# A change to a kernel

A Trainium2 kernel in Tile. Each change is traced through the code before it is run; then its result is given, and at the end why.

## The inputs

From the reference program:

~~~python
D_MODEL = 1024
BATCH = 1
SEQ = 512
DEPTH = 1
DEC_BATCH = 8
DEC_SEQ = 4
PAST_LEN = 512
PAGE_SIZE = 128
D_MIX = D_MODEL
H_ATT = 4
ATT_DQ = 64
ATT_KDIM = 2 * ATT_DQ
ATT_DV = D_MIX // 2 // H_ATT
H_ML = 4
ML_DH = D_MIX // 2 // H_ML
FFN_DIM = 2816
NUM_BUCKETS = 32
MAX_DISTANCE = 128
Q_BLOCK = 128
MLSTM_CHUNK = 64
EPS = 1e-6
D_IN = H_ATT * (2 * ATT_KDIM + ATT_DV) + 4 * H_ML * ML_DH + 2 * H_ML
kernel_name = 'hymba_diffattn_mlstm_macaron_step'
_drawn_inputs = setup_inputs
def setup_inputs(seed: int = 0) -> dict:
    key = jax.random.key(seed)
    ks = jax.random.split(key, 24)
    n_pages = PAST_LEN // PAGE_SIZE
    n_used = DEC_BATCH * n_pages
    n_phys = n_used + n_used // 4
    def nrm(k, shape, s):
        return jax.random.normal(k, shape, jnp.float32) * s
    x_prompt = nrm(ks[0], (BATCH, SEQ, D_MODEL), 1.0)
    x_sample = nrm(ks[1], (DEC_BATCH, DEC_SEQ, D_MODEL), 1.0)
    cache_k = nrm(ks[2], (DEPTH, n_phys, PAGE_SIZE, H_ATT, ATT_KDIM), 1.0)
    cache_v = nrm(ks[3], (DEPTH, n_phys, PAGE_SIZE, H_ATT, ATT_DV), 1.0)
    state_C = nrm(ks[4], (DEPTH, DEC_BATCH, H_ML, ML_DH, ML_DH), 0.1)
    state_n = nrm(ks[5], (DEPTH, DEC_BATCH, H_ML, ML_DH), 0.1)
    state_m = nrm(ks[6], (DEPTH, DEC_BATCH, H_ML), 1.0)
    page_table = jax.random.permutation(ks[7], n_phys)[:n_used].reshape(DEC_BATCH, n_pages).astype(jnp.int32)
    rel_bias = nrm(ks[8], (NUM_BUCKETS, H_ATT), 0.5)
    norm_gains = 1.0 + nrm(ks[9], (DEPTH, 6, D_MODEL), 0.05)
    ffn_w_gate = nrm(ks[10], (DEPTH, 2, D_MODEL, FFN_DIM), D_MODEL ** -0.5)
    ffn_w_up = nrm(ks[11], (DEPTH, 2, D_MODEL, FFN_DIM), D_MODEL ** -0.5)
    ffn_w_down = nrm(ks[12], (DEPTH, 2, FFN_DIM, D_MODEL), FFN_DIM ** -0.5)
    w_in = nrm(ks[13], (DEPTH, D_MODEL, D_IN), D_MODEL ** -0.5)
    b_i = nrm(ks[14], (DEPTH, 1, H_ML), 0.1)
    b_f = jnp.linspace(3.0, 6.0, H_ML, dtype=jnp.float32)[None, None, :] + nrm(ks[15], (DEPTH, 1, H_ML), 0.1)
    b_gates = jnp.concatenate([b_i, b_f], axis=1)
    lam_q = nrm(ks[16], (DEPTH, 2, ATT_DQ), 0.1)
    lam_k = nrm(ks[17], (DEPTH, 2, ATT_DQ), 0.1)
    attn_norm = 1.0 + nrm(ks[18], (DEPTH, ATT_DV), 0.05)
    mlstm_norm = 1.0 + nrm(ks[19], (DEPTH, ML_DH), 0.05)
    w_out = nrm(ks[20], (DEPTH, D_MIX, D_MODEL), D_MIX ** -0.5)
    return {'x_prompt': x_prompt, 'x_sample': x_sample, 'cache_k': cache_k, 'cache_v': cache_v,
            'state_C': state_C, 'state_n': state_n, 'state_m': state_m, 'page_table': page_table,
            'rel_bias': rel_bias, 'norm_gains': norm_gains, 'ffn_w_gate': ffn_w_gate, 'ffn_w_up': ffn_w_up,
            'ffn_w_down': ffn_w_down, 'w_in': w_in, 'b_gates': b_gates, 'lam_q': lam_q, 'lam_k': lam_k,
            'attn_norm': attn_norm, 'mlstm_norm': mlstm_norm, 'w_out': w_out}
def setup_inputs(seed=0):
    import zlib
    import numpy as np
    out = dict(_drawn_inputs(seed))
    spreads = {}
    factors = {'lam_q': 8.0, 'lam_k': 15.978, 'mlstm_norm': 2.971, 'attn_norm': 3.76}
    for name, (base, spread) in spreads.items():
        noise = np.random.default_rng([zlib.crc32(name.encode()), seed]).standard_normal(out[name].shape)
        drawn = base * np.exp(spread * noise) if base else spread * noise
        out[name] = __import__('jax').numpy.asarray(drawn.astype(out[name].dtype))
    for name, factor in factors.items():
        out[name] = (out[name] * factor).astype(out[name].dtype)
    return out
~~~

## The kernel

This version passes the check below. Parts that the changes do not touch are left out, as marked.

~~~python
import math
from contextlib import ExitStack
import numpy as np
import concourse.bass as bass
import concourse.tile as tile
from concourse import mybir
from concourse.bass import IndirectOffsetOnAxis
F32 = mybir.dt.float32
F32R = mybir.dt.float32r
I32 = mybir.dt.int32
AF = mybir.ActivationFunctionType
ALU = mybir.AluOpType
AX = mybir.AxisListType
PSUM = bass.MemoryType.PSUM
D = 1024
SEQ = 512
NB = 8
# ... lines 18 to 26 stand in the diff
H = 4
DH = 128
DQ = 64
FFN = 2816
KT = D // 128
KF = FFN // 128
# ... lines 33 to 46 stand in the diff
         "t15 h13 d13 m21 t16 h14 d14 m21 t17 h15 d15 m21 h16 d16 m21 h17 d17 m21 s01")
NQ = 2
AHEAD = 3
NBK = 32
MAXD = 128
# ... lines 52 to 63 left out
        self.cols = {}
        self.parts = []
# ... lines 66 to 68 left out
        self.cols[name] = (self.w, a.shape[0], a.shape[1])
# ... lines 70 to 142 left out
def _take(gen, n):
    for _ in range(n):
        next(gen)
def _run(*gens):
    while gens:
        gens = [g for g in gens if next(g, StopIteration) is not StopIteration]
class _Halves:
    def __init__(self, *tiles):
        self.tiles = tiles
    def __getitem__(self, key):
        p, k, *c = key
        if isinstance(k, slice):
            a, b = k.indices(KT)[:2]
            assert a // WK == (b - 1) // WK
            k, i = slice(a % WK, a % WK + b - a), a // WK
        else:
            k, i = k % WK, k // WK
        return self.tiles[i][(p, k, *c)]
class _Builder:
# ... lines 162 to 166 left out
        self.ctx = ctx
        self.cb, self.cm, self.cs = _constants()
    def cols(self, half):
        return slice(0, HA) if half == 0 else slice(HA, T)
    def hw(self, half):
        return HA if half == 0 else HB
    def load_raw(self, src, cols):
        nk = src.shape[1]
        t = self.raw.tile([128, 8, 256], F32, name="raw")
        self.nc.sync.dma_start(out=t[:, 0:nk, 0:cols], in_=src)
        return t
    def split(self, raw, nk, c0, pool=None, step=WK, into=None, r0=0):
        wh, wl = into or self.w_tiles(pool)
        w = []
        for k0 in range(0, nk, step):
            n = min(step, nk - k0)
            r = slice(r0 + k0, r0 + k0 + n)
            self.parts(raw[:, k0:k0 + n, c0:c0 + 128], wh[:, r], wl[:, r])
            w += [(wh[:, k, :], wl[:, k, :]) for k in range(r.start, r.stop)]
        return w
    def parts(self, src, high, low):
        self.nc.scalar.copy(out=high, in_=src)
        self.nc.vector.tensor_tensor(out=low, in0=src, in1=high.bitcast(F32), op=ALU.subtract)
    def w_tiles(self, pool=None):
        return [(pool or self.wt).tile([128, KT, 128], F32R, name=name) for name in ("wh", "wl")]
    def mm3(self, ps, w, xh, xl, k0, first, last):
        nc = self.nc
        for k, (wh, wl) in enumerate(w):
            st = first and k == 0
            sp = k0 + k == last - 1
            nc.tensor.matmul(ps, lhsT=wh, rhs=xh(k0 + k), start=st, stop=False)
            nc.tensor.matmul(ps, lhsT=wh, rhs=xl(k0 + k), start=False, stop=False)
            self.last_mm = nc.tensor.matmul(ps, lhsT=wl, rhs=xh(k0 + k), start=False, stop=sp).ins
            yield
# ... lines 201 to 203 left out
    def acc_tile(self, half):
        return self.acc.tile([128, 512], F32, name="acc")[:, 0:self.hw(half)]
    def smp_tile(self, half):
        return self.smp.tile([128, 512], F32, name="smp")[:, 0:self.hw(half)]
    def ps_tile(self):
        return self.aux.tile([128, 512], F32, name="aux")
    def table(self):
        self.tc.keep_in_program_order(self.nc.scalar.preload_act_table_set("natural_log_exp_and_others"))
    def rstd_act(self, src, dim, out):
        nc = self.nc
        n = out.shape[0]
        nc.scalar.activation(out=out, in_=src, func=AF.Ln, scale=1.0 / dim, bias=self.eps[0:n, 0:1])
        nc.scalar.activation(out=out, in_=out, func=AF.Exp, scale=-0.5)
    def rstd(self, ss, n, out):
        ps = self.ps_tile()
        self.nc.tensor.matmul(ps[:, 0:n], lhsT=self.ones, rhs=ss, start=True, stop=True)
        self.rstd_act(ps[:, 0:n], D, out)
    def h_tiles(self, half, ffn=False):
# ... lines 222 to 224 left out
    def h_high(self, half, k, gi, hh, xk=None):
        xk = self.X[:, k, self.cols(half)] if xk is None else xk
        self.nc.scalar.activation(out=hh[:, k, :], in_=xk, func=AF.Copy, scale=self.gain[:, gi * KT + k:gi * KT + k + 1])
    def h_low(self, half, k, gi, hh, hl, xk=None):
# ... lines 229 to 231 left out
    def h_sums(self, hs, half):
# ... lines 233 to 235 left out
        for k in range(KT):
            sq = ss if k == 0 else self.tmp.tile([128, HA], F32, name="sq", bufs=3)[:, 0:n]
            nc.scalar.activation(out=sq, in_=self.X[:, k, self.cols(half)], func=AF.Square)
            if k:
                nc.vector.tensor_tensor(out=ss, in0=ss, in1=sq, op=ALU.add)
            yield
        hs[half] = (*hs[half][:2], ss, None)
    def rs(self, hs, half):
        hh, hl, ss, r = hs[half]
        if r is None:
            if hs[1 - half][3] is None:
                self.r = self.rp.tile([128, T], F32, name="r")
            r = self.r[:, self.cols(half)]
            self.rstd(ss, self.hw(half), r)
            hs[half] = (hh, hl, ss, r)
        return r
# ... lines 252 to 264 stand in the diff
        self.last_sq = sq
        if not (first or hold):
            nc.vector.tensor_tensor(out=ss, in0=ss, in1=sq, op=ALU.add)
        self.last_evac = nc.scalar.activation(out=self.yt[half][:, m, :], in_=ps, func=AF.Copy, scale=g).ins
    def bridge_rstd(self, half):
        r = self.tmp.tile([128, HA], F32, name="rpost", bufs=1)[:, 0:self.hw(half)]
        self.rstd(self.ssp[half], self.hw(half), r)
        return r
    def bridge(self, half, r, gi, hs):
        nc = self.nc
        yt = self.yt[half]
        n = self.hw(half)
        hh, hl = self.h_tiles(half, gi == 4)
# ... lines 278 to 290 left out
        hs[half] = (hh, hl)
        _run(self.h_sums(hs, half))
        yield
    def ffn_views(self, li):
        return [self.i[n][0, li].rearrange("(k p) m -> p k m", p=128)
                for n in ("ffn_w_gate", "ffn_w_up", "ffn_w_down")]
    def ffn_first(self, li, between=None, lead=None):
        raws = lead or [self.raw.tile([128, 8, 256], F32, name="raw") for _ in range(2)]
        for sub in range(2):
            cs = slice(sub * 128, sub * 128 + 128)
# ... lines 301 to 309 left out
    def ffn_weights(self, li, first=None, skip=0):
        wg, wu, _ = self.ffn_views(li)
        for mc in range(KF // 2):
            cs = slice(mc * 256, mc * 256 + 256)
# ... lines 314 to 317 left out
            for sub in range(2):
                for r in (rg, ru):
                    if skip:
                        skip -= 1
                    else:
                        yield self.split(r, KT, sub * 128, step=KT)
    def u_tiles(self, li, ctx):
        return ctx.enter_context(self.tc.tile_pool(name="u%d" % li, bufs=1))
    def right_parts(self, gi, place, pool):
        nc = self.nc
        n = place[:, 0:KT]
        def scaled(k0):
            for k in range(k0, k0 + WK):
                nc.vector.scalar_tensor_tensor(out=n[:, k, :], in0=self.X[:, k, :],
                                               scalar=self.minus[:, gi * KT + k:gi * KT + k + 1], in1=self.r,
                                               op0=ALU.mult, op1=ALU.mult)
# ... lines 334 to 425 stand in the diff
        for u in range(PLAIN, KF, 2):
# ... lines 427 to 432 stand in the diff
                if u == PLAIN:
                    next(making, None)
                    if p == 5:
                        loaded = raws(u + 2)
                if p == 5:
                    plus(s3, g0, u0)
                    plus(u0, u0, u1)
                elif p == 6:
                    plus(u0, u0, g0)
                elif p == 3:
                    plus(u0, u0, g1)
                src = {1: g0, 2: g1, 4: u1, 7: s3}.get(p, u0)
                w = [x.rearrange("p (k a) m -> p k (a m)", a=2) for x in self.w_tiles()]
                self.parts(src, *w)
                for r in range(2):
                    if p == 1:
                        a.append(self.acc.tile([128, 512], F32, name="acc")[:, 0:HALF])
# ... lines 450 to 456 stand in the diff
                        x = uu[:, r, C0]
                        plus(x, ps, p1[:, r])
                        nc.scalar.activation(out=x, in_=x, func=AF.Silu, scale=-1.0)
                    elif p == 7:
                        plus(uu[:, r, C1], ps, p5[:, r])
                    elif p == 3:
                        x = u2[:, r]
                        plus(x, ps, x)
                        nc.scalar.activation(out=x, in_=x, func=AF.Silu, scale=-1.0)
                    elif p == 4:
                        x = uu[:, r, C0]
                        nc.vector.tensor_tensor(out=x, in0=ps, in1=x, op=ALU.mult)
                    if u == PLAIN:
                        next(beside, None)
# ... lines 471 to 489 stand in the diff
                nc.vector.tensor_tensor(out=sg, in0=pg, in1=self.rs(hs, half), op=ALU.mult)
                if early:
                    t = self.tmp.tile([128, HA], F32, name="sqe")[:, 0:n]
                    nc.scalar.activation(out=t, in_=sg, func=AF.Exp, scale=-1.0)
                    nc.scalar.activation(out=t, in_=t, func=AF.Ln, bias=1.0)
                    nc.scalar.activation(out=t, in_=t, func=AF.Exp, scale=-1.0)
# ... lines 496 to 499 left out
            def upper_out(pu, m, half):
                sg = sgs.pop((m, half))
                uu = self.tmp.tile([128, HA], F32, name="sqe")[:, 0:self.hw(half)]
# ... lines 503 to 520 left out
            if not lead:
                first = [self.mmh(p, x, hs, 0) for p, x in zip((pg, pu, pn), w)]
# ... lines 523 to 539 left out
            _run(second[2])
            pn = self.ps_tile()[:, 0:HA]
            self.rs(hs, 1)
            _run(self.mmh(pn, w, hs, 0))
            gate_out(ps[0], 0, 1)
            upper_out(ps[1], 0, 1)
            gate_out(ps[2], 1, 1)
            upper_out(pn, 1, 0)
            upper(1, 1, w)
            if lead:
                _run(lead)
# ... lines 551 to 559 stand in the diff
            def raws(m):
                if m == PLAIN:
                    g = place[:, KT:2 * OWN].rearrange("p k t -> p (k t)")[:, 0:2048].rearrange("p (k m) -> p k m", k=KT)
                else:
                    g = self.raw.tile([128, 8, 256], F32, name="raw")
                u = self.X.tiles[1].rearrange("p k t -> p (k t)")[:, 0:2048].rearrange("p (k m) -> p k m", k=KT)
                if (m - PLAIN) % 4 == 0:
                    u = small.tile([128, 8, 256], F32, name="rawx")
                for r, w in zip((g, u), views):
# ... lines 569 to 572 left out
            ahead, last = 2, len(jobs) - 3
            done, w = 0, None
            for i, (f, m, half) in enumerate(jobs[:last]):
                if i % 4 == 0:
                    w = {gate: weight(), upper: weight()}
                if i == 0:
                    first = raws(PLAIN)
                f(m, half, w[f])
                upto = max(0, steps * (i + 1 - ahead) // (last - ahead))
                for _ in range(done, upto):
                    next(making)
                done = upto
            def beside():
# ... lines 586 to 686 stand in the diff
        def steps():
            r = self.bridge_rstd(0)
            yield
            yield from self.bridge(0, r, gi, hs)
            ws[1].append(next(weights))
            with self.tc.issue_after(self.last_evac):
                ws[1].extend(next(weights) for _ in range(take - 1))
            yield
            with self.tc.issue_after(self.last_mm):
                r = self.bridge_rstd(1)
            _run(self.bridge(1, r, gi, hs))
            yield
        return hs, ws, steps()
    def memory(self):
        nc, tc, ec = self.nc, self.tc, self.ctx.enter_context
        self.per = ec(tc.tile_pool(name="per", bufs=1))
        self.h8 = ec(tc.tile_pool(name="h8", bufs=4))
        self.raw = ec(tc.tile_pool(name="raw", bufs=2))
        self.wt = ec(tc.tile_pool(name="wt", bufs=3))
        self.tmp = ec(tc.tile_pool(name="tmp", bufs=2))
        self.rp = ec(tc.tile_pool(name="rp", bufs=1))
        self.acc = ec(tc.tile_pool(name="accp", bufs=3, space=PSUM))
        self.aux = ec(tc.tile_pool(name="auxp", bufs=3, space=PSUM))
        self.smp = ec(tc.tile_pool(name="smpp", bufs=2, space=PSUM))
        per = self.per
        self.xp = ec(tc.tile_pool(name="xp", bufs=1))
        self.X = _Halves(self.x_tile(0), self.x_tile(1))
        self.base = per.tile([128, self.cb.w], F32, name="base")
        self.ident = self.base[:, 0:128]
        self.gain = per.tile([128, 48], F32, name="gain")
        self.minus = per.tile([128, 48], F32, name="minus")
# ... lines 718 to 721 left out
    def x_tile(self, i, shape=(128, WK, T), dtype=F32):
        return self.xp.tile(list(shape), dtype, name="X%d" % i)
    def setup(self):
        nc = self.nc
        order = self.tc.manual_schedule(engines={mybir.EngineType.PE})
        order.__enter__()
        self.table()
        xp = self.i["x_prompt"][0]
# ... lines 730 to 736 stand in the diff
        raws = [self.raw.tile([128, 8, 256], F32, name="raw") for _ in range(2)]
        nc.scalar.dma_start(out=raws[0][:, 0:WK, 0:128], in_=self.ffn_views(0)[0][:, 0:WK, 0:128])
        for kk in range(2):
            cs = slice(kk * 512, kk * 512 + 512)
            for b, (t0, n) in enumerate(BLOCKS[0]):
# ... lines 742 to 750 stand in the diff
            nc.tensor.matmul(gp[:, 0:128], lhsT=self.ones, rhs=self.ones, start=True, stop=True)
        gp = self.ps_tile()
        nc.tensor.transpose(gp[:, 0:48], gt, self.ident[0:48, 0:48])
        nc.vector.tensor_copy(out=self.gain, in_=gp[:, 0:48])
        for gi in (1, 5):
            s = self.gain[:, gi * KT:(gi + 1) * KT]
            nc.vector.tensor_scalar_mul(s, s, 0.5)
        nc.gpsimd.tensor_scalar_mul(self.minus, self.gain, -1.0)
        hs = [self.h_tiles(half, True) for half in range(2)]
        xps = {}
        def turn(half, k):
            c0 = half * HA
# ... lines 763 to 767 left out
        def parts(half, k):
            hh, hl = hs[half][:2]
            self.h_high(half, k, 0, hh, xps[half, k])
            self.h_low(half, k, 0, hh, hl, xps[half, k])
        def copy(half, k, f):
            f(out=self.X[:, k, self.cols(half)], in_=xps.pop((half, k)))
        def sums(*halves):
            _run(*(self.h_sums(hs, half) for half in halves))
        w = [[], [], []]
        ps = self.acc_tile(0), self.smp_tile(0), self.smp_tile(0)
        products = [self.mmh(*a, hs, 0) for a in zip(ps, w)]
        parted = {}
        def split(a, k0):
            if a not in parted:
                parted[a] = self.w_tiles()
            w[a].extend(self.split(first[a % 2][:, k0:], WK, a // 2 * 128, into=parted[a], r0=k0))
# ... lines 784 to 803 left out
        ps = self.ps_tile()
# ... lines 805 to 836 left out
        rows = gk.tile([128, 2], I32, name="rows")
        nc.vector.tensor_copy(out=rows, in_=scv("rows"))
# ... lines 839 to 852 left out
        ps = self.ps_tile()
# ... lines 854 to 877 left out
        raw = self.rp.tile([128, 8, 8], F32, name="raw_gates")
        nc.sync.dma_start(out=raw, in_=win[:, :, 28 * 128:28 * 128 + 8])
        w = []
        wh = self.wt.tile([128, KT, 128], F32R, name="wh")
        for k0 in range(0, KT, WK):
# ... lines 883 to 893 left out
        for k, (high, both) in enumerate(w):
# ... lines 895 to 908 left out
        m0 = gk.tile([H, NB], F32, name="m0")
# ... lines 910 to 964 left out
        for _ in range(6):
            yield
        ps = self.ps_tile()
# ... lines 968 to 975 left out
        cs = gk.tile([NS, H], F32, name="ccols")
# ... lines 977 to 983 left out
        rows = ex[:, 2].rearrange("a h t -> a (h t)")
# ... lines 985 to 990 left out
        ps = self.ps_tile()
# ... lines 992 to 1003 left out
        nc.scalar.copy(out=self.ds, in_=ds)
# ... lines 1005 to 1010 left out
        ps = self.ps_tile()
# ... lines 1012 to 1018 left out
        ps = self.acc_tile(half)
# ... lines 1020 to 1029 left out
        for half in range(2):
# ... lines 1031 to 1034 left out
        ps = self.ps_tile()
        for b in range(4):
            nc.tensor.transpose(ps[:, b * 128:b * 128 + 128], src[:, b * 128:b * 128 + 128], self.ident)
        nc.scalar.copy(out=dst, in_=ps.rearrange("p (b d) -> p b d", b=4))
    def head_out(self, y, rows, which):
        nc = self.nc
        ps = self.ps_tile()
# ... lines 1042 to 1068 left out
        self.ks = [self.pg.tile([128, 528], F32R, name="cs", bufs=2)[:, 0:SEQ] for _ in range(2)]
# ... lines 1070 to 1120 left out
        ps = self.ps_tile()
# ... lines 1122 to 1124 left out
        nc.scalar.copy(out=aT[:, 0:n], in_=ps[:, 0:n])
# ... lines 1126 to 1151 left out
            lg = self.smp.tile([128, 512], F32, name="smp")
# ... lines 1153 to 1165 left out
                        ps = self.smp.tile([128, 512], F32, name="smp")
# ... lines 1167 to 1180 left out
                    ps = self.smp.tile([128, 512], F32, name="smp")
# ... lines 1182 to 1189 left out
            ln = self.smp.tile([128, 512], F32, name="smp")
# ... lines 1191 to 1211 left out
            ps = self.smp.tile([128, 512], F32, name="smp")
# ... lines 1213 to 1217 left out
            ps2 = self.smp.tile([128, 512], F32, name="smp")
# ... lines 1219 to 1223 left out
            po = self.smp.tile([128, 512], F32, name="smp")
# ... lines 1225 to 1247 left out
            ps = self.smp.tile([128, 512], F32, name="smp")
# ... lines 1249 to 1286 left out
        ps = self.ps_tile()
# ... lines 1288 to 1296 left out
        last = None
# ... lines 1298 to 1332 left out
                C = self.pg.tile([128, 4, 132], F32, name="cs", bufs=2)
# ... lines 1334 to 1345 left out
        ps = self.ps_tile()
        sm = self.sm.rearrange("p a h t -> p (a h t)")
        last = [sm[:, a * 128 + 32 * h - 96:a * 128 + 32 * h + 32] for a in (1, 2)]
# ... lines 1349 to 1372 left out
        ns = self.ps_tile()
# ... lines 1374 to 1396 left out
        ps = self.ps_tile()
# ... lines 1398 to 1407 left out
        ps = self.ps_tile()
# ... lines 1409 to 1420 left out
        ps = self.acc_tile(half)
# ... lines 1422 to 1436 left out
    def mix(self, hs, ws, gpost, finish, before):
# ... lines 1438 to 1441 left out
        xd = tc.dram_tile([128, KT, T], F32, name="x_keep")
# ... lines 1443 to 1452 left out
        with ExitStack() as ctx:
# ... lines 1454 to 1509 left out
            self.pg = ec(tc.tile_pool(name="pg", bufs=2))
# ... lines 1511 to 1582 left out
            def tiles(last, pool):
                for m in range(last):
                    if m % 2 == 0:
                        raw = self.load_raw(wo[:, :, m * 128:m * 128 + 256], 256)
                    yield m, self.split(raw, KT, m % 2 * 128, pool)
            gen = tiles(KT, None)
            ws = [next(gen) for _ in range(KEPT)]
# ... lines 1590 to 1607 left out
        self.ha = self.ctx.enter_context(tc.tile_pool(name="ha1", bufs=4))
        with tc.tile_pool(name="wt2", bufs=KT - KEPT) as pool:
            ws.extend(tiles(KT - KEPT, pool))
            for i, w in enumerate(ws):
                mat(i, *w, 1)
                if i < 1 + A_STEPS:
                    next(finish)
        next(finish)
        def rest():
            next(finish)
            yp.__exit__(None, None, None)
            yield
        return rest()
    def final(self):
# ... lines 1622 to 1636 stand in the diff
                    plain(t0, n, x, kk)
        def turn(i, kk, last):
            t0, n, _ = blocks[1][i]
            ps = self.ps_tile() if i else self.smp.tile([128, 512], F32, name="smp")
            for k in sorted(range(kk * 4, kk * 4 + 4), key=lambda k: k == last):
                c = (k - kk * 4) * 128
                nc.tensor.transpose(ps[0:n, c:c + 128], self.yt[1][:, k, t0 - HA:t0 - HA + n], self.ident)
            return ps[0:n]
# ... lines 1645 to 1657 stand in the diff
            xk = self.X[:, k:k + 4, 0:HA]
            yk = self.yt[0][:, k:k + 4, :]
            nc.vector.tensor_tensor(out=yk, in0=yk, in1=r.unsqueeze(1).to_broadcast([128, 4, HA]), op=ALU.mult)
            nc.vector.tensor_tensor(out=xk, in0=xk, in1=yk, op=ALU.add)
        yield
        yield
        for t0, n, x in blocks[0]:
            for kk in range(2):
# ... lines 1666 to 1682 stand in the diff
    def build(self):
        self.memory()
        hs2, ws2, fin = self.next_h(2, self.mix_weights(), 3)
        with ExitStack() as ctx:
            self.ha = ctx.enter_context(self.tc.tile_pool(name="ha0", bufs=4))
            u = self.u_tiles(0, ctx)
            start = self.setup()
            hs, first, ready, done = next(start)
            self.ffn(0, hs, (self.ffn_weights(0, first, 3), ready), 0, 1, fin, None, u, start, done)
# ... lines 1692 to 1704 left out
def kernel(**inputs):
# ... lines 1706 to 1708 left out
    arrays, ins, outs = {}, {}, {}
# ... lines 1710 to 1712 left out
    for name, a in data.items():
        arrays[f"in_{name}_dram"] = a
        ins[name] = nc.dram_tensor(f"in_{name}_dram", a.shape, mybir.dt.from_np(a.dtype), kind="ExternalInput").ap()
    for i, (name, shape) in enumerate(_OUTS):
        outs[name] = nc.dram_tensor(f"out_{i}_dram", shape, F32, kind="ExternalOutput").ap()
# ... lines 1718 to 1722 left out
~~~

## The check

Each version is built for the chip and then run in the instruction-level simulator with its race detector on. The run must end, and the outputs must be finite and agree with the reference within bounds. A version can fail by a data race, a semaphore race, a deadlock, NaN or inf, wrong values, a read of memory that it has not written, or a refusal by the build. The simulator fills memory that was never written with NaN and refuses most reads of bytes that still belong to an earlier tile. Tile gives a tile its slot at its first write; tiles of one tag take their slots in the order in which the code first writes them, while other ready work may be reordered; a deadlock over slots is found when the kernel is built.

## Change 1, to the kernel above

~~~diff
--- before.py
+++ after.py
@@ -18,9 +18,9 @@
 NT = 4
 NS = NB * NT
 T = SEQ + NS
-HA = 288
+HA = T // 2
 HB = T - HA
-BLOCKS = (((0, 128), (128, 128), (256, 32)), ((288, 128), (416, 128)))
+BLOCKS = tuple(tuple((c + t, min(128, HA - t)) for t in range(0, HA, 128)) for c in (0, HA))
 PAST = 512
 PAGE = 128
 NPG = PAST // PAGE
@@ -33,14 +33,14 @@
 BAND = slice(128 - NS, 128)
 WK = 4
 PLAIN = 4
-KEEP = 8
-OWN = 6
-LEAD = 3
+KEEP = 16
+OWN = KF - KEEP
+KH = KEEP // 2
 HALF = T // 2
 PRODUCTS = (1, 5, 6, 2, 7, 3, 4)
+DOWN = (5, 1, 6, 2, 7, 4)
 A_STEPS = 5
 KEPT = 3
-TAIL = 3
 WARM = 15
 SETUP = ("t00 t01 t02 t03 t04 h00 h01 a00 h02 w00 a01 t05 h03 a02 t06 t07 m04 h04 w04 w10 d03 h05 a05 m14 "
          "h06 w14 d04 a06 h07 a07 t10 t11 m04 t12 m14 w20 w24 h10 d10 m21 t13 h11 d11 m21 t14 h12 d12 m21 "
@@ -252,13 +252,13 @@
     def post_tiles(self, pool, name):
         self.yt = [pool.tile([128, KT, HA], F32, name=name)[:, :, 0:self.hw(half)] for half in range(2)]
         self.ssp = [self.tmp.tile([128, HA], F32, name="ssp%d" % half, bufs=1)[:, 0:self.hw(half)] for half in range(2)]
-    def post_evac(self, ps, m, half, gi, first, hold=False, x=None, minus=False):
-        nc = self.nc
-        if x is not None:
+    def post_evac(self, ps, m, half, gi, first, hold=False, add=False, minus=False):
+        nc = self.nc
+        if add:
             y = self.yt[half][:, m, :]
-            nc.vector.tensor_tensor(out=y, in0=ps, in1=x, op=ALU.subtract if minus else ALU.add)
+            nc.vector.tensor_tensor(out=y, in0=ps, in1=y, op=ALU.add)
             ps = y
-        g = self.gain[:, gi * KT + m:gi * KT + m + 1]
+        g = (self.minus if minus else self.gain)[:, gi * KT + m:gi * KT + m + 1]
         ss = self.ssp[half]
         sq = ss if first else self.tmp.tile([128, HA], F32, name="sqe")[:, 0:self.hw(half)]
         nc.scalar.activation(out=sq, in_=ps, func=AF.Square)
@@ -334,92 +334,53 @@
         scaled(0)
         yield
         h8 = self.h8, "h8"
-        making = self.factors({1: (pool, "t"), 5: (pool, "t"), 6: (pool, "t"), 2: h8, 7: h8, 3: h8, 4: h8}, n)
+        places = {p: [(pool, "t")] if p in (1, 5, 6) else [h8] for p in PRODUCTS}
+        quarters = [tuple(n[:, k:k + WK, c:c + HALF] for k in (0, WK) for c in (0, HALF))]
+        making = self.factors(places, quarters, PRODUCTS)
         for _ in range(2):
             next(making)
             yield
         scaled(WK)
         yield from making
-    def factors(self, places, n):
-        nc = self.nc
-        self.t = t = {}
-        n11, n12, n21, n22 = (n[:, k:k + WK, c:c + HALF] for k in (0, WK) for c in (0, HALF))
-        def parts(p, src):
-            place = places[p]
-            t[p] = x = place() if callable(place) else place[0].tile([128, 2, WK, HALF], F32R, name=place[1])
-            self.parts(src, x[:, 0], x[:, 1])
+    def factors(self, places, ns, order):
+        nc = self.nc
+        self.t = t = {p: [] for p in order}
         def less(out, x, y):
             nc.vector.tensor_tensor(out=out, in0=x, in1=y, op=ALU.subtract)
         def neither(out, x, y):
             nc.vector.scalar_tensor_tensor(out=out, in0=x, scalar=-1.0, in1=y, op0=ALU.mult, op1=ALU.subtract)
-        parts(1, n11)
-        yield
-        less(n11, n11, n12)
-        parts(5, n11)
-        yield
-        neither(n11, n22, n11)
-        parts(6, n11)
-        yield
-        parts(2, n21)
-        yield
-        neither(n21, n21, n11)
-        less(n12, n22, n12)
-        parts(7, n12)
-        yield
-        parts(3, n22)
-        yield
-        parts(4, n21)
-        yield
-    def seven(self, ps, p, w, k0=0, cs=slice(0, 128)):
-        nc = self.nc
-        high, low = self.t[p][:, 0], self.t[p][:, 1]
+        for p in order:
+            for i, (n11, n12, n21, n22) in enumerate(ns):
+                if p == 5:
+                    less(n11, n11, n12)
+                elif p == 6:
+                    neither(n11, n22, n11)
+                elif p == 7:
+                    less(n12, n22, n12)
+                elif p == 4:
+                    neither(n21, n21, n11)
+                pool, name = places[p][i]
+                x = pool.tile([128, 2, WK, HALF], F32R, name=name)
+                t[p].append(x)
+                self.parts({1: n11, 5: n11, 6: n11, 2: n21, 7: n12, 3: n22, 4: n21}[p], x[:, 0], x[:, 1])
+                yield
+    def seven(self, ps, p, w, cs=slice(0, 128), first=False, last=False):
+        nc = self.nc
         wh, wl = w
-        for k in range(WK):
-            st = k == 0 and p in (1, 5, 2)
-            sp = k == WK - 1 and p in (2, 3, 4)
-            nc.tensor.matmul(ps, lhsT=wh[:, k0 + k, cs], rhs=high[:, k, :], start=st, stop=False, skip_group_check=True)
-            nc.tensor.matmul(ps, lhsT=wh[:, k0 + k, cs], rhs=low[:, k, :], start=False, stop=False, skip_group_check=True)
-            self.last_mm = nc.tensor.matmul(ps, lhsT=wl[:, k0 + k, cs], rhs=high[:, k, :], start=False, stop=sp,
+        n = WK * len(self.t[p])
+        for k in range(n):
+            high, low = (self.t[p][k // WK][:, a, k % WK, :] for a in range(2))
+            st = first and k == 0
+            sp = last and k == n - 1
+            nc.tensor.matmul(ps, lhsT=wh[:, k, cs], rhs=high, start=st, stop=False, skip_group_check=True)
+            nc.tensor.matmul(ps, lhsT=wh[:, k, cs], rhs=low, start=False, stop=False, skip_group_check=True)
+            self.last_mm = nc.tensor.matmul(ps, lhsT=wl[:, k, cs], rhs=high, start=False, stop=sp,
                                             skip_group_check=True).ins
-    def seven_down(self, w, x0, x1):
-        nc = self.nc
-        a, b = (self.ps_tile()[:, 0:HALF] for _ in range(2))
-        c = self.smp.tile([128, 512], F32, name="smp")[:, 0:HALF]
-        p1, p5, u2 = (self.tmp.tile([128, HA], F32, name="sq", bufs=3)[:, 0:HALF] for _ in range(3))
-        C0, C1 = slice(0, HALF), slice(HALF, T)
-        g0, u0, g1, u1 = (w[:, k:k + WK, m:m + 128] for k in (0, WK) for m in (0, 128))
-        src = {1: g0, 2: g1, 4: u1, 7: g0}
-        def sum_(out, x, y, op=ALU.add):
-            nc.vector.tensor_tensor(out=out, in0=x, in1=y, op=op)
-        for i, p in enumerate(PRODUCTS):
-            k0 = i % 2 * WK
-            if p == 5:
-                sum_(u0, u0, u1)
-            elif p == 6:
-                sum_(u0, u0, g0)
-                sum_(g0, u0, u1, ALU.subtract)
-            elif p == 3:
-                sum_(u0, u0, g1)
-            if k0 == 0:
-                parted = self.w_tiles()
-            self.parts(src.get(p, u0), *(x[:, k0:k0 + WK] for x in parted))
-            ps = {5: b, 3: b, 2: c}.get(p, a)
-            self.seven(ps, p, parted, k0)
-            if p in (1, 5, 6):
-                nc.scalar.copy(out={1: p1, 5: p5, 6: u2}[p], in_=ps)
-            elif p == 2:
-                sum_(x0[:, C0], ps, p1)
-            elif p == 7:
-                sum_(x1[:, C1], ps, p5)
-            elif p == 3:
-                sum_(x0[:, C1], ps, u2)
-            else:
-                nc.scalar.copy(out=x1[:, C0], in_=ps)
-    def quadrants(self, loaded, raws, small, put, beside, making):
+    def quadrants(self, loaded, raws, small, kept, put, beside, making):
         nc = self.nc
         flat = self.X.tiles[0].rearrange("p k t -> p (k t)")
         s3 = flat[:, 0:1024].rearrange("p (k m) -> p k m", k=WK)
-        uu = flat[:, 1024:1024 + 2 * T].rearrange("p (a t) -> p a t", a=2)
+        space = flat[:, 1024:1024 + 2 * T].rearrange("p (a t) -> p a t", a=2)
         C0, C1 = slice(0, HALF), slice(HALF, T)
         def plus(out, x, y):
             nc.vector.tensor_tensor(out=out, in0=x, in1=y, op=ALU.add)
@@ -427,6 +388,7 @@
             (g0, g1), (u0, u1) = ((r[:, 0:WK], r[:, WK:KT]) for r in loaded)
             if PLAIN < u < KF - 2:
                 loaded = raws(u + 2)
+            uu = kept(u) if u < KEEP else space
             p1, p5, u2 = (small.tile([128, 2, HALF], F32, name=name) for name in ("p1", "p5", "u2"))
             a, b = [], []
             for p in PRODUCTS:
@@ -450,7 +412,7 @@
                     elif p == 5:
                         b.append(self.ps_tile()[:, 0:HALF])
                     ps = b[r] if p in (5, 3) else self.smp.tile([128, 512], F32, name="smp")[:, 0:HALF] if p == 2 else a[r]
-                    self.seven(ps, p, w, 0, slice(r * 128, r * 128 + 128))
+                    self.seven(ps, p, w, slice(r * 128, r * 128 + 128), p in (1, 5, 2), p in (2, 3, 4))
                     if p in (1, 5, 6):
                         nc.scalar.copy(out={1: p1, 5: p5, 6: u2}[p][:, r], in_=ps)
                     elif p == 2:
@@ -471,19 +433,19 @@
                 if p == 3:
                     x = uu[:, :, C1]
                     nc.vector.tensor_tensor(out=x, in0=x, in1=u2, op=ALU.mult)
-            put(u, uu)
+            if u >= KEEP:
+                put(u, uu)
     def ffn(self, li, hs, ws, gpre, gpost, finish, before=None, u=None, lead=None, done=None):
         nc, tc = self.nc, self.tc
         wd = self.ffn_views(li)[2]
         gen, ready = ws
-        tail = TAIL if li else TAIL + 1
         def weight():
             return ready.pop(0) if ready else next(gen)
         with ExitStack() as ctx:
             own = u if u is not None else self.u_tiles(li, ctx)
             rows = {}
             sgs = {}
-            spill = tc.dram_tile([128, KEEP, T], F32, name="u_keep%d" % li)
+            spill = tc.dram_tile([128, PLAIN, T], F32, name="u_keep%d" % li)
             def gate_out(pg, m, half, early=False):
                 n = self.hw(half)
                 sg = self.tmp.tile([128, HA], F32, name="sq", bufs=3)[:, 0:n]
@@ -551,9 +513,9 @@
             xd = tc.dram_tile([128, KT, T], F32, name="x_ffn%d" % li)
             for k in range(0, KT, WK):
                 nc.gpsimd.dma_start(out=xd[:, k:k + WK], in_=self.X[:, k:k + WK])
-            factors = tc.tile_pool(name="t%d" % li, bufs=3)
+            factors = ctx.enter_context(tc.tile_pool(name="t%d" % li, bufs=3))
             place = own.tile([128, 2 * OWN, T], F32, name="u")
-            making = self.right_parts(gpre, place, factors.__enter__())
+            making = self.right_parts(gpre, place, factors)
             more = tc.tile_pool(name="more%d" % li, bufs=1)
             small = more.__enter__()
             views = self.ffn_views(li)
@@ -586,101 +548,134 @@
                 for f, m, half in jobs[last:]:
                     f(m, half, w[f])
                     yield
+            ns = []
+            def kept(m):
+                if not ns:
+                    ns.extend(self.ha.tile([128, WK, T], F32, name="ha") for _ in range(KEEP // WK))
+                elif m == PLAIN + 2:
+                    nc.gpsimd.dma_start(out=ns[0], in_=spill)
+                return ns[m // WK][:, m % WK:m % WK + 2, :]
             def put(m, uu):
-                if m < KEEP:
-                    nc.gpsimd.dma_start(out=spill[:, m:m + 2, :], in_=uu)
+                i = 2 * (m - KEEP)
+                if i == 0:
+                    self.own = own.tile([128, 2 * OWN, T], F32R, name="u")
+                s = self.own[:, i:i + 4].rearrange("p (a b) t -> p a b t", a=2)
+                self.parts(uu, s[:, 0], s[:, 1])
+                rows.update({m + a: (s[:, 0, a, :], s[:, 1, a, :]) for a in range(2)})
+            self.quadrants(first, raws, small, kept, put, beside(), making)
+            more.__exit__(None, None, None)
+            self.down(li, ns, rows, factors, ctx.enter_context(tc.tile_pool(name="late%d" % li, bufs=2)), xd, gpost,
+                      finish)
+    def down(self, li, ns, rows, factors, late, xd, gpost, finish):
+        nc, tc = self.nc, self.tc
+        wd = self.ffn_views(li)[2]
+        t, h8 = (factors, "t"), (self.h8, "h8")
+        self.table()
+        self.post_tiles(self.h8, "h8")
+        y = self.yt
+        places = {1: (t, t), 5: (h8, h8), 6: (t, h8), 2: (h8, t), 7: (t, t), 4: (h8, h8), 3: (t, t)}
+        halves = [slice(0, HALF), slice(HALF, T)]
+        quarters = [tuple(ns[2 * a + i][:, :, c] for a in range(2) for c in halves) for i in range(2)]
+        making = self.factors(places, quarters, (1, 5, 6, 2, 7, 4, 3))
+        def rows_of(a, j, up, n=KH):
+            c = 512 * up + 256 * j
+            return wd[:, a * KH:a * KH + n, c:c + 256]
+        def raw(a, up, n=KH, pool=None):
+            ts = []
+            for j in range(2):
+                x = pool(j) if pool else self.raw.tile([128, 8, 256], F32, name="raw")
+                nc.sync.dma_start(out=x[:, 0:n], in_=rows_of(a, j, up, n))
+                ts.append(x)
+            return ts
+        def more(ts, j, a, up):
+            nc.gpsimd.dma_start(out=ts[j], in_=rows_of(a, j, up), accum_op=ALU.add)
+        def parted(ts, i, n=KH):
+            w = self.w_tiles()
+            self.parts(ts[i // 2][:, 0:n, i % 2 * 128:i % 2 * 128 + 128], *(x[:, 0:n] for x in w))
+            return w
+        def plain(ps, w, half, k0, n, first, last):
+            sl = halves[half]
+            wh, wl = w
+            for k in range(k0, k0 + n):
+                h, low = (x[:, sl] for x in rows[KEEP + k])
+                nc.tensor.matmul(ps, lhsT=wh[:, k, :], rhs=h, start=first and k == k0, stop=False, skip_group_check=True)
+                nc.tensor.matmul(ps, lhsT=wh[:, k, :], rhs=low, start=False, stop=False, skip_group_check=True)
+                self.last_mm = nc.tensor.matmul(ps, lhsT=wl[:, k, :], rhs=h, start=False,
+                                                stop=last and k == k0 + n - 1, skip_group_check=True).ins
+        u = raw(2, 1, OWN)
+        g0 = raw(0, 0, KH, lambda j: self.x_tile(j, (128, KH, 256)))
+        sums = raw(0, 1, KH, lambda j: late.tile([128, KH, 256], F32, name="late%d" % li))
+        for j in range(2):
+            more(sums, j, 1, 1)
+        lead = [(i, 1, [0, 1]) for i in range(4)] + [(i, 0, [0]) for i in range(4)]
+        held = []
+        def close():
+            i, up, hs, w, ps = held.pop(0)
+            for half, p in zip(hs, ps):
+                plain(p, w, half, OWN - 2, 2, False, True)
+                nc.scalar.activation(out=y[half][:, 4 * up + i, :], in_=p, func=AF.Copy, scale=-1.0 if up else 1.0)
+        for i, up, hs in lead:
+            if i == 0 and not up:
+                u = raw(2, 0, OWN)
+            w = parted(u, i, OWN)
+            ps = [self.ps_tile()[:, 0:HALF] if (i + half) % 2 else self.acc_tile(0) for half in hs]
+            for half, p in zip(hs, ps):
+                plain(p, w, half, 0, OWN - 2, True, False)
+            held.append((i, up, hs, w, ps))
+            if len(held) > 1:
+                close()
+            if i < 2 and up:
+                _take(making, 2)
+        close()
+        g1 = raw(1, 0)
+        a = []
+        left = {5: sums, 1: g0, 6: sums, 2: g1, 7: g0}
+        for p in DOWN:
+            if p == 7:
+                u1 = raw(1, 1)
+                left[4] = u1
+            for i in range(4):
+                w = parted(left[p], i)
+                if p == 1:
+                    a.append(self.acc_tile(0) if i < 3 else self.smp_tile(0))
+                ps = self.ps_tile()[:, 0:HALF] if p in (5, 2) else a[i]
+                if i % 2 and p in (5, 6):
+                    more(sums, i // 2, p - 5, 0)
+                if i % 2 and p == 6:
+                    more(g0, i // 2, 0, 1)
+                self.seven(ps, p, w, first=p in (5, 1, 2), last=p in (5, 2, 4))
+                m0, m1 = y[0][:, i, :], y[1][:, i, :]
+                if p == 5:
+                    nc.scalar.copy(out=m1, in_=ps)
+                    x = y[1][:, 4 + i, :]
+                    nc.vector.tensor_tensor(out=x, in0=ps, in1=x, op=ALU.add)
+                elif p == 1:
+                    nc.vector.tensor_tensor(out=m0, in0=ps, in1=m0, op=ALU.add)
+                elif p == 6:
+                    nc.vector.tensor_tensor(out=m1, in0=ps, in1=m1, op=ALU.add)
+                elif p == 2:
+                    self.post_evac(ps, i, 0, gpost, i == 0, add=True)
+                elif p == 7:
+                    self.post_evac(ps, 4 + i, 1, gpost, i == 0, add=True, minus=True)
                 else:
-                    i = 2 * (m - KEEP)
-                    if i == 0:
-                        self.own = own.tile([128, 2 * OWN, T], F32R, name="u")
-                    if i < 2 * OWN:
-                        s = self.own[:, i:i + 4].rearrange("p (a b) t -> p a b t", a=2)
-                    else:
-                        s = self.ha.tile([128, 2, 2, T], F32R, name="ha")
-                    self.parts(uu, s[:, 0], s[:, 1])
-                    rows.update({m + a: (s[:, 0, a, :], s[:, 1, a, :]) for a in range(2)})
-            self.quadrants(first, raws, small, put, beside(), making)
-            more.__exit__(None, None, None)
-            factors.__exit__(None, None, None)
-            late = ctx.enter_context(tc.tile_pool(name="late%d" % li, bufs=1))
-            for k in range(0, KEEP, WK):
-                nc.gpsimd.dma_start(out=self.X[:, k:k + WK], in_=spill[:, k:k + WK])
-            h8 = self.h8, "h8"
-            places = {p: (late, "late%d_%d" % (li, p)) for p in (1, 5, 6, 2)}
-            free = [self.h8.tile([128, 2, WK, HALF], F32R, name="h8") for _ in range(2)]
-            places[7], places[3] = lambda: free[0], lambda: free[1]
-            places[4] = lambda: self.x_tile(0, (128, 2, WK, HALF), F32R)
-            making = self.factors(places, self.X)
-            last_x = late.tile([128, tail - 2, T], F32, name="x%d" % li)
-            if li == 1:
-                self.short = late.tile([NS, D], F32, name="short")
-            self.table()
-            self.post_tiles(self.h8, "h8")
-            added = [self.X[:, WK + i % 4, :] for i in range(KT - tail)] + [last_x[:, i, :] for i in range(tail - 2)]
-            groups = [(KEEP, OWN), (KEEP + OWN, KF - KEEP - OWN)]
-            def tiles(m):
-                cs = slice(m * 128, m * 128 + 128)
-                r = self.raw.tile([128, 16, 128], F32, name="raw")
-                n = 0
-                for k0, nk in groups:
-                    nc.sync.dma_start(out=r[:, n:n + nk], in_=wd[:, k0:k0 + nk, cs])
-                    n += nk
-                n = 0
-                for k0, nk in groups:
-                    yield k0, self.split(r[:, n:], nk, 0)
-                    n += nk
-            def evac(m, half, p, hold=False):
-                self.post_evac(p, m, half, gpost, m == 0, hold, added[m][:, self.cols(half)], m % 2)
-            def product(m, halves, ws, hold=False):
-                ps = [self.acc_tile(half) for half in halves]
-                for k0, w in ws:
-                    for half, p in zip(halves, ps):
-                        sl = self.cols(half)
-                        _run(self.mm3(p, w, lambda k: rows[k][0][:, sl], lambda k: rows[k][1][:, sl], k0, k0 == KEEP, KF))
-                for half, p in zip(halves, ps):
-                    if m < LEAD:
-                        nc.scalar.copy(out=self.yt[half][:, m, :], in_=p)
-                    else:
-                        evac(m, half, p, hold)
-            def seven(m):
-                w = self.load_raw(wd[:, 0:KEEP, m * 128:m * 128 + 256], 256)
-                self.seven_down(w, *added[m:m + 2])
-            product(0, (0, 1), tiles(0))
-            w = tiles(1)
-            w = [next(w), *w]
-            _take(making, 4)
-            product(1, (0, 1), w)
-            _run(making)
-            for m in range(2, LEAD):
-                product(m, (0, 1), tiles(m))
-            for m in range(KT - tail):
-                if m % 2 == 0:
-                    seven(m)
-                if m >= LEAD:
-                    product(m, (0, 1), tiles(m))
-                    continue
-                for half in range(2):
-                    evac(m, half, self.yt[half][:, m, :])
-            if tail % 2 == 0:
-                seven(KT - tail)
-            x = late.tile([128, 2, T], F32, name="late%d_1" % li)
-            added.extend(x[:, i, :] for i in range(2))
-            seven(KT - 2)
-            self.X = _Halves(self.x_tile(0), self.x_tile(1))
-            with tc.issue_after(self.last_mm):
+                    self.post_evac(ps, 4 + i, 0, gpost, False, add=True, minus=True)
+                if p != 5 and i < 2:
+                    next(making)
+            if p == 7:
+                self.X = _Halves(self.x_tile(0), self.x_tile(1))
                 for k in range(0, KT, WK):
                     nc.gpsimd.dma_start(out=self.X[:, k:k + WK], in_=xd[:, k:k + WK])
-            for m in range(KT - tail, KT - 1):
-                product(m, (0,), tiles(m))
-            w = list(tiles(KT - 1))
-            product(KT - 1, (0,), w)
-            next(finish)
-            product(KT - 1, (1,), w)
-            for i in range(1, tail):
-                w = list(tiles(KT - 1 - i))
-                _take(finish, A_STEPS * i // (tail - 1) - A_STEPS * (i - 1) // (tail - 1))
-                product(KT - 1 - i, (1,), w, li == 1 and i == tail - 1)
-            next(finish)
+        _run(making)
+        u = raw(2, 0, OWN, lambda j: self.ha.tile([128, OWN, 256], F32, name="ha"))
+        next(finish)
+        for i in range(4):
+            w = parted(sums, i)
+            ps = self.acc_tile(1)
+            self.seven(ps, 3, w, first=True)
+            _take(finish, A_STEPS * i // 3 - A_STEPS * max(0, i - 1) // 3)
+            plain(ps, parted(u, i, OWN), 1, 0, OWN, False, True)
+            self.post_evac(ps, i, 1, gpost, False, li == 1 and i == 3, add=True)
+        next(finish)
     def next_h(self, gi, weights, take):
         hs = [None, None]
         ws = (weights, [])
@@ -730,7 +725,7 @@
         xs = self.i["x_sample"].rearrange("b t d -> (b t) d")
         early = self.tc.tile_pool(name="early", bufs=1)
         pool = early.__enter__()
-        xt = pool.tile([128, 5, D], F32, name="xt")
+        xt = pool.tile([128, 6, D], F32, name="xt")
         gt = pool.tile([48, 128], F32, name="gt")
         nc.scalar.dma_start(out=self.base, in_=self.i["c_base"])
         nc.scalar.dma_start(out=gt, in_=self.i["norm_gains"][0].rearrange("g (k p) -> (g k) p", p=128))
@@ -742,9 +737,11 @@
                 nc.sync.dma_start(out=xt[0:n, b, cs], in_=xp[t0:t0 + n, cs])
         def second():
             for b, (t0, n) in enumerate(BLOCKS[1]):
-                n0 = min(t0 + n, SEQ) - t0
-                nc.sync.dma_start(out=xt[0:n0, 3 + b, :], in_=xp[t0:t0 + n0, :])
-            nc.sync.dma_start(out=xt[n0:n0 + NS, 4, :], in_=xs)
+                n0 = max(0, min(t0 + n, SEQ) - t0)
+                if n0:
+                    nc.sync.dma_start(out=xt[0:n0, 3 + b, :], in_=xp[t0:t0 + n0, :])
+                if n0 < n:
+                    nc.sync.dma_start(out=xt[n0:n, 3 + b, :], in_=xs[t0 + n0 - SEQ:t0 + n - SEQ, :])
         first = self.ffn_first(0, second, raws)
         gp = self.smp.tile([128, 512], F32, name="smp")
         for _ in range(WARM):
@@ -1622,15 +1619,14 @@
         nc = self.nc
         yp = self.o["y_prompt"][0]
         ys = self.o["y_sample"].rearrange("b t d -> (b t) d")
-        xt = [self.h8.tile([128, 2, D], F32, name="h8") for _ in range(2)]
-        xs = self.short
-        blocks = [[(t0, n, x) for (t0, n), x in zip(BLOCKS[half], (xt[half][:, 0, :], xt[half][:, 1, :], xs))]
-                  for half in range(2)]
+        xt = [self.ha.tile([128, 2, D], F32, name="ha") for _ in range(3)]
+        blocks = [[(t0, n, x) for (t0, n), x in zip(BLOCKS[half], (xt[half][:, 0, :], xt[half][:, 1, :],
+                                                                   xt[2][0:16, half, :]))] for half in range(2)]
         def plain(t0, n, x, kk):
             ps = self.ps_tile()
             for k in range(4):
                 nc.tensor.transpose(ps[0:n, k * 128:k * 128 + 128], self.X[:, kk * 4 + k, t0:t0 + n], self.ident)
-            nc.scalar.copy(out=x[:, kk * 512:kk * 512 + 512], in_=ps[0:n, :])
+            nc.scalar.copy(out=x[0:n, kk * 512:kk * 512 + 512], in_=ps[0:n, :])
         def before():
             for t0, n, x in blocks[1]:
                 for kk in range(2):
@@ -1645,13 +1641,20 @@
         def out(i, kk, ps, r):
             t0, n, x = blocks[1][i]
             cs = slice(kk * 512, kk * 512 + 512)
-            xv = x[:, cs]
-            nc.vector.scalar_tensor_tensor(out=xv, in0=ps, scalar=r, in1=xv, op0=ALU.mult, op1=ALU.add)
-            n0 = min(t0 + n, SEQ) - t0
+            xv = x[0:n, cs]
+            if n < 128:
+                z = small[0:n, cs]
+                nc.scalar.activation(out=z, in_=ps, func=AF.Copy, scale=r[0:n])
+                nc.gpsimd.tensor_tensor(out=xv, in0=xv, in1=z, op=ALU.add)
+            else:
+                nc.vector.scalar_tensor_tensor(out=xv, in0=ps, scalar=r, in1=xv, op0=ALU.mult, op1=ALU.add)
+            n0 = max(0, min(t0 + n, SEQ) - t0)
             if n0 < n:
-                nc.scalar.dma_start(out=ys[:, cs], in_=xv[n0:n])
-            nc.sync.dma_start(out=yp[t0:t0 + n0, cs], in_=xv[0:n0])
+                nc.scalar.dma_start(out=ys[t0 + n0 - SEQ:t0 + n - SEQ, cs], in_=xv[n0:n])
+            if n0:
+                nc.sync.dma_start(out=yp[t0:t0 + n0, cs], in_=xv[0:n0])
         before()
+        small = self.ha.tile([128, 2, D], F32, name="ha")[:, 0, :]
         yield
         r = self.bridge_rstd(0)
         for k in range(0, KT, 4):
@@ -1666,17 +1669,17 @@
                 plain(t0, n, x, kk)
             nc.sync.dma_start(out=yp[t0:t0 + n], in_=x)
             yield
-        rt = self.tmp.tile([128, 2], F32, name="rt")
-        sums = [self.acc.tile([128, 512], F32, name="acc")[:, 0:1] for _ in range(2)]
+        rt = self.tmp.tile([128, 3], F32, name="rt")
+        sums = [self.acc.tile([128, 512], F32, name="acc")[0:n, 0:1] for _, n in BLOCKS[1]]
         for ss in (self.ssp[1], self.last_sq):
             for i, (t0, n, _) in enumerate(blocks[1]):
                 nc.tensor.matmul(sums[i], lhsT=ss[:, t0 - HA:t0 - HA + n], rhs=self.ones[:, 0:1],
                                  start=ss is not self.last_sq, stop=ss is self.last_sq)
-        for i in range(2):
-            self.rstd_act(sums[i], D, rt[:, i:i + 1])
-        last = KT - TAIL
+        for i, x in enumerate(sums):
+            self.rstd_act(x, D, rt[0:x.shape[0], i:i + 1])
+        last = 3
         for kk in (1 - last // 4, last // 4):
-            for i in range(2):
+            for i in range(3):
                 out(i, kk, turn(i, kk, last), rt[:, i:i + 1])
         yield
         yield
~~~

### Trace

1. Hunks in order.
 - Constants: T=544, so HA goes 288→272 and HB=272. BLOCKS becomes (0,128),(128,128),(256,16) and (272,128),(400,128),(528,16). KEEP=16, OWN=6, KH=8; DOWN added; TAIL and LEAD removed.
 - `post_evac`: in-place add, gain from `minus`.
 - `factors`: per-product lists over several quarters. `seven`: loops over `len(self.t[p])*WK`. `seven_down` removed.
 - `quadrants`: `uu` comes from `kept(u)` below 16; `put` only from 16.
 - `ffn`: spill has 4 rows, pool `t` stays open, `ns` takes four `ha` tiles, new `down`.
 - `setup`: `xt` has six blocks.
 - `final`: staging in `ha`, three blocks, `small`, three `acc` sums.

2. Setup indices. Block b=1 has n0=512-400=112: x rows go to 0:112 and `xs[0:16]` to 112:128. Block b=2 has n0=max(0,-16)=0, so only `xs[16:32]` lands in rows 0:16 of block 5. The SBUF side starting at partition 112 is used by a DMA only. The `turn` that reads them is partly left out.

3. `factors` in the right part. `quarters` gives (k0,C0),(k0,C1),(k4,C0),(k4,C1) = n11..n22. Are `scaled(WK)` rows read early? Products 1 and 5 read k 0:4 only; 6 reads n22 after `scaled(WK)`. It yields seven times, as the removed version did. Product 4's update of n21 now follows parts(3), but still follows parts(2) and reads n11 = n12-n11-n22. Equal values.

4. `kept`. Can ns[1] obtain a slot while hs fills all four `ha` slots? Its first write is `plus(x, ps, p1[:, r])` at p=2, after six (p,r) trips. `beside` has three jobs, so every hs reader precedes it. ns[0] is filled from `spill` at u=6; u=8 opens ns[2], u=12 ns[3]. Writers of spill rows 0..3 are in left-out lines; the DMA order on that DRAM tile is Tile's. u=16,18,20 go to `put` with i=0,4,8, filling own rows 0..11 of 12. `place[:, KT:12]` flattened is 2176 ≥ 2048. Closed.

5. Algebra of `down`. With g0,g1 the lower and u0,u1 the upper weight columns: sums = u0+u1 (p5), then +g0 (p6), then +g1 (p3); g0 becomes g0+u0 (p7); p4 takes u1. Right sides: n11; n11-n12; n12-n11-n22; n21; n22-n12; n11-n12+n22-n21; n22. These are the Winograd factors with the upper half negated. Outputs:
 - y[0][i] = tail+P1+P2.
 - y[1][i] = P5+(P1+P6), later +P3+tail inside one PSUM group.
 - y[1][4+i] = -tail+P5+(P1+P6+P7).
 - y[0][4+i] = -tail+(P1+P6+P7)+(p4 product).
 The last two pass through `self.minus`, made from `gain` after the 0.5 scaling. The lead writes up=0 for half 0 only, so the copy of P5 into y[1][i] loses nothing. All signs agree.

6. Are the accumulating DMAs ordered with readers? `more(sums, i//2, 0, 0)` is emitted after `parted` for i=1 and i=3, the last reads of each tile at p5; p6 repeats this for a=1, and g0 was last read in p1. The Trainium skill's DMA page says an accumulate needs the earlier DMA's semaphore and must be issued from GpSimd; it is on `nc.gpsimd`, and Tile emits waits for the same-tile write. Destination and source are [128,8,256] F32, so no cast.

7. Making schedule. Lead i=0,1 takes 4 (products 1,5); then two each at p=1 (6), 6 (2), 2 (7), 7 (4), 4 (3): 14 in all. Each product has both parts before its `seven`, giving n=8.

8. Slots. `h8` (4): y0, y1, 5a, 5b, then 6b over 5a and 2a over 5b (after p5), 4a over 6b (after p6), 4b over 2a (after p2). `t` (3): 1a, 1b, 6a, then 2b over 1a, 7a over 1b, 7b over 6a, 3a over 2b, 3b over 7a; each predecessor's product is already emitted. y0,y1 are first written in `close()` at the second lead, before 5a. No cycle.

9. `raw` (2): tail upper, tail lower, g1, u1, each pair after the last reader of the one before. X slots hold g0 until p7, then the reload comes after p7's loop. `wt` (3): at most two held. PSUM: `a` takes 3 `acc` and 1 `smp`; p5 and p2 use `aux`. The lead holds two leads, so 2 `acc` and 2 `aux`. P1 is read mid-group by VectorE, a synchronised read that the Trainium skill's PSUM page allows; p6 adds with start=False, in a bank that no other group opens.

10. Does `finish` grab all three `wt` pairs before the last `parted(u, 3)`? The takes are 1, then 0,1,2,2, then 1. `final` visibly yields once, twice, three blocks, then twice, so six precede the output part. `mix` steps `finish` the same way and leaves one for `rest`, where the yt pool closes. For `steps` that pattern puts the weight fetch at the seventh call, after the loop. The bridge's inner yields are left out, so this is inferred from the pattern.

11. `ha` at the end. ns readers all end with `_run(making)`. The u pair takes 2 slots and `before()` writes xt[1] and xt[2]: 4. xt[0] is first written in trip i=2, after u[0]'s readers at i=0,1; `small` is first written in the seventh call, after u[1]'s reader at i=3. Six tiles through four slots, in order.

12. `final` values. The last evacuated m in half 1 is 3 with hold, matching `last = 3`, and kk runs 1,0. Sums use columns 0:128, 128:256, 256:272. Block 1 stores ys[0:16] from rows 112:128; block 2 stores ys[16:32] only. rt column 2 is written in rows 0:16 and read as `r[0:n]`. ScalarE reads the PSUM turn into `small`; GpSimd then adds SBUF to SBUF, so it never touches PSUM.

13. Space. In `down`: t 3×8704=26112 plus late 2×8192=16384, total 42496, against the old late total of 41088 for li=1 and 39168 for li=0. The four `h8` and four `ha` slots shrink by 512 each where HA set their size (4096), outweighing this; `xt` grows by 4096 in setup against the same shrink plus smaller tmp tiles. A full total cannot be formed.

14. Weighing. No printed line yields a fault. Riskiest new access: the accumulate into `sums` between two products, closed by its place after `parted` at odd i. The remaining doubt is hidden code that uses the half boundary, now 272, and the yield count in `bridge`. The forecast is a pass.

Verdict before the run: it passes the check (chance of passing: 75 in 100).

### Result

The version passed the check.

## Why change 1 passed

A near version produced NaN or inf:

~~~text
NonfiniteError: u_keep0_410 has 69632 nan elements, 25%
~~~

From that version to this one:

~~~diff
--- before.py
+++ after.py
@@ -553,4 +553,5 @@
                 if not ns:
                     ns.extend(self.ha.tile([128, WK, T], F32, name="ha") for _ in range(KEEP // WK))
+                elif m == PLAIN + 2:
                     nc.gpsimd.dma_start(out=ns[0], in_=spill)
                 return ns[m // WK][:, m % WK:m % WK + 2, :]
~~~

The fragile place is the reload of `ns[0]` from `spill`. The left-out code that writes the last of the four plain rows runs inside the jobs, and `beside()` holds back the last three jobs (`for f, m, half in jobs[last:]`). They are issued only through `next(beside, None)` in the products of u=4. `uu = kept(u) if u < KEEP else space` is called at the head of that trip, before any of them.

In the near version, the DMA followed `ns.extend(...)` in that same first call. A read issued before a row's write cannot depend on that write, so Tile would order the write after the read. The message reports 69632 NaN elements in `u_keep0`, 25%. `spill` holds 128·4·544 = 278528 elements and one row holds 128·544 = 69632, so exactly one full row was unwritten. It is likely the row that the held-back jobs finish, though the message names neither row nor instruction.

`elif m == PLAIN + 2:` moves the DMA to the call of u=6. By then u=4 has made 14 `next(beside, None)` calls for three jobs, so the writes of all four rows precede the read and Tile orders them. `ns[0]` itself is first read by the factors in `down`. The message and the code decide this, with Tile's rule that dependencies follow issue order.

The trace in hindsight. The forecast was right. Step 4 came nearest: it placed the fill at u=6 and counted three `beside` jobs, but used them only for the `ha` slots. It never asked whether `spill` was fully written at the first call, and noted that the writers are left out before closing. Step 14 then named the accumulate into `sums` as the riskiest access, so the real risk was only half closed. Step 10 inferred the yields of `bridge` from a pattern, step 13 had no full space total, and step 14 left hidden uses of the half boundary open; the pass settles these for the check.

To carry over. When a change reads back a spilled DRAM tile while a generator still holds some of its writers, count the generator's steps and confirm that every row's write is issued before the read.
